# A change to a kernel

A Trainium2 kernel in raw Bass. Each change is traced through the code before it is run; then its result is given, and at the end why.

## The inputs

From the reference program:

~~~python
D_MODEL = 1024
BATCH = 1
SEQ = 256
DEPTH = 1
CHUNK = 64
LEFT_CHUNKS = 8
BAND = LEFT_CHUNKS + 1
N_HEADS = 16
HEAD_DIM = 64
D_ATTN = N_HEADS * HEAD_DIM
MAX_REL = 128
D_RNN = D_MODEL
N_RG_BLOCKS = 16
RG_BLOCK = D_RNN // N_RG_BLOCKS
CONV_W = 4
RG_C = 8.0
D_FF = ((8 * D_MODEL // 3 + 255) // 256) * 256
IN_COLS = 3 * D_ATTN + 2 * D_RNN + 2 * D_MODEL
EPS = 1e-6
NEG_INF = -1e30
DEPTH_2 = 2
N_MIXERS = 2
DN_HEADS = 8
DN_HEAD_DIM = 128
DN_DIM = DN_HEADS * DN_HEAD_DIM
DN_CONV = 4
DN_CHUNK = 64
DN_IN = 4 * DN_DIM + 2 * DN_HEADS
MB_HEADS = 8
MB_HEAD_DIM = D_MODEL // MB_HEADS
MB_DIM = MB_HEADS * MB_HEAD_DIM
MB_BLOCK = 256
MB_TOPK = 3
MB_QCHUNK = 16
D_FF_2 = 4 * D_MODEL
RMS_EPS = 1e-6
N_DN_LAYERS = (DEPTH_2 + 1) // 2
N_MB_LAYERS = DEPTH_2 // 2
_drawn_inputs = setup_inputs
def setup_inputs(seed=0):
    out = dict(first_inputs(seed))
    for name, value in second_inputs(seed + 1).items():
        if name != "x":
            out[name + "_2"] = value
    return out
def setup_inputs(seed=0):
    import zlib
    import numpy as np
    out = dict(_drawn_inputs(seed))
    spreads = {}
    factors = {'b_merge': 32.961,
     'conv_b': 2.708,
     'b_rg_r': 59.542,
     'b_rg_i': 39.567,
     'mix_norm_g_2': 2.701,
     'dn_out_norm_g_2': 5.394,
     'final_norm_g_2': 7.711,
     'mlp_norm_g_2': 8.0}
    for name, (base, spread) in spreads.items():
        noise = np.random.default_rng([zlib.crc32(name.encode()), seed]).standard_normal(out[name].shape)
        drawn = base * np.exp(spread * noise) if base else spread * noise
        out[name] = __import__('jax').numpy.asarray(drawn.astype(out[name].dtype))
    for name, factor in factors.items():
        out[name] = (out[name] * factor).astype(out[name].dtype)
    return out
~~~

## The kernel

This version passes the check below. Parts that the changes do not touch are left out, as marked.

~~~python
from contextlib import ExitStack
import concourse.bass as bass
from concourse import mybir
F32 = mybir.dt.float32
F32R = mybir.dt.float32r
ALU = mybir.AluOpType
ACT = mybir.ActivationFunctionType
AX_X = mybir.AxisListType.X
P = 128
D = 1024
TOK = 256
KB = D // P
TT = TOK // P
# ... lines 14 to 16 left out
KROWS = CW // D
# ... lines 18 to 20 left out
EPS = 1e-6
# ... lines 22 to 37 left out
        self.name, self.first, self.n = name, first, n
# ... lines 39 to 46 left out
        self.seg, self.j, self.i = seg, j, i
        self.base = seg.first + j
# ... lines 49 to 62 left out
def steps(eng, seg, body, head=0, tail=0):
    for j in range(head):
        body(Step(seg, j, None))
    turns = (seg.n - head - tail) // SLOTS
    at = head
    if turns >= 2:
        with eng.Fori(0, turns, 1) as i:
            for j in range(SLOTS):
                body(Step(seg, head + j, i))
        at += turns * SLOTS
    for j in range(at, seg.n):
        body(Step(seg, j, None))
class Chain:
# ... lines 76 to 81 left out
    def wait(self, eng, n=None):
        eng.wait_ge(self.sem, self.n if n is None else n)
def build(nc, a):
    seg = plan()
    K1 = 1024
    base = -(-nc.sbuf_base // 64) * 64
    def sb(name, shape, dt, kib):
        return nc.alloc_sbuf_tensor_at(name, shape, dt, offset=base + int(kib * K1) // 32 * 32)
    RC = sb("RC", [P, 4], F32, 111.3)
# ... lines 91 to 93 left out
    Z = 111.75
# ... lines 95 to 102 left out
    IDENT = sb("IDENT", [P, P], F32, 105)
    ONES = sb("ONES", [P, P], F32, 105.5)
    NALI = sb("NALI", [P, TOK], F32, 106)
# ... lines 106 to 109 left out
    EPSC = sb("EPSC", [P, 1], F32, 109.5)
# ... lines 111 to 119 left out
    GC = sb("GC", [P, 16], F32, 110.8)
    EGC = sb("EGC", [P, 16], F32, 110.9)
    BETA = sb("BETA", [P, 16], F32, 111)
    BEG = sb("BEG", [P, 8], F32, 111.1)
    LAST = sb("LAST", [P, 8], F32, 111.2)
# ... lines 125 to 142 left out
    HH = sb("HH", [P, 32, TOK], F32R, Z + 0)
    HL = sb("HL", [P, 32, TOK], F32R, Z + 32)
    SG = sb("SG", [P, SLOTS, 512], F32, Z + 64)
    HP = sb("HP", [P, SLOTS, 512], F32, Z + 70)
    UQ = sb("UQ", [P, 24, TOK + 3], F32, Z + 0)
# ... lines 148 to 157 stand in the diff
    LM = sb("LM", [P, 7, P], F32, Z + 91.5)
    SQK = sb("SQK", [P, KB, TOK], F32, Z + 64.5)
    TAP2 = sb("TAP2", [P, 2, TOK], F32, Z + 80.5)
    TX = sb("TX", [P, 8, P], F32, Z + 0)
    TY = sb("TY", [P, 16, P], F32, Z + 8)
# ... lines 163 to 165 left out
    VB = sb("VB", [P, 16, P], F32, 96)
    KD = sb("KD", [P, 8, P], F32, Z + 40.5)
# ... lines 168 to 171 left out
    OD = sb("OD", [P, KB, TOK], F32, Z + 16)
    DOH = sb("DOH", [P, KB, TOK], F32R, Z + 32.5)
    DOL = sb("DOL", [P, KB, TOK], F32R, Z + 8)
    OSQ = sb("OSQ", [P, KB, TOK], F32, Z + 56.5)
# ... lines 176 to 182 left out
    with ExitStack() as ctx:
        PS = ctx.enter_context(nc.psum_tensor("PS", [P, 8, 512], F32))
        def sem(name):
            return ctx.enter_context(nc.semaphore(name))
        raw_in = [sem(f"raw_in{s}") for s in range(SLOTS)]
        x_in = [sem(f"x_in{p}") for p in range(4)]
        piece_in = [sem(f"piece_in{p}") for p in range(6)]
        hi_done = sem("hi_done")
# ... lines 191 to 205 stand in the diff
        block = ctx.enter_context(nc.Block())
        def cols(w, c0, n=NCOL):
            return w.rearrange("(k p) n -> p k n", p=P)[:, :, bass.ds(c0, n)]
        def rows(w, r0):
            return w.rearrange("(k p) n -> p k n", p=P)[:, bass.ds(r0, KROWS), :]
        def source(name, rel):
            if name in ("xr", "qk", "v", "gr", "gab"):
                first = {"xr": 3072, "qk": 0, "v": 2048, "gr": 4096, "gab": 5120}[name]
# ... lines 214 to 273 left out
        def split_hi(act, st, ahead="next"):
# ... lines 275 to 281 left out
            act.activation(WH[:, k], RAW[:, k], ACT.Copy).then_inc(hi_done, 1)
        def split_lo(dve, st, ahead="next"):
# ... lines 284 to 288 left out
            dve.tensor_tensor(WL[:, k], RAW[:, k], WH[:, k].bitcast(F32), ALU.subtract).then_inc(lo_done, 1)
        def product(pe, out, wh, wl, xh, xl, start, stop):
            pe.matmul(out, wh, xh, start=start, stop=False, skip_group_check=True)
            pe.matmul(out, wh, xl, start=False, stop=False, skip_group_check=True)
            return pe.matmul(out, wl, xh, start=False, stop=stop, skip_group_check=True)
        def bank_free(pe, st):
            if st.i is not None or st.base >= SLOTS:
                pe.wait_ge(freed[st.slot], st.uses(-SLOTS))
        def order_of(pieces):
# ... lines 298 to 309 stand in the diff
                    pe.wait_ge(pieces[0], pieces[1] + k // 2 + 1)
                out = PS[:, st.slot, b * TOK:(b + 1) * TOK]
                part = slice(b * P, b * P + P)
                first = k == 0 and (pieces is None or b == 0)
                if tokens_out:
                    mm = product_t(pe, out, xh[:, k, part], xl[:, k, part], h[:, k], l[:, k], first, k == KB - 1)
                else:
                    mm = product(pe, out, h[:, k, part], l[:, k, part], xh[:, k], xl[:, k], first, k == KB - 1)
            mm.then_inc(mm_done, 1)
# ... lines 319 to 324 left out
        def multiply_wide(pe, st, pieces=None, between=None):
# ... lines 326 to 329 left out
            for n, (b, k) in enumerate(order_of(pieces)):
                if n == KB and between:
                    between()
                if pieces is not None and b == 0 and k % 2 == 0:
                    pe.wait_ge(pieces[0], pieces[1] + k // 2 + 1)
# ... lines 335 to 345 left out
        def multiply_rows(pe, st, ready):
# ... lines 347 to 350 left out
            first = st.i is None and st.j == 0
# ... lines 352 to 355 left out
            for k, b in order:
                xh = HH[:, bass.ds(st.rel * KROWS + k, 1), :].rearrange("p k t -> p (k t)")
                xl = HL[:, bass.ds(st.rel * KROWS + k, 1), :].rearrange("p k t -> p (k t)")
# ... lines 359 to 523 left out
        def attn_shift(dve, ch, n):
            moba = n >= 8
            dve.wait_ge(s_.scored, n + 1)
            for e, (h, *_) in enumerate(heads(n)):
                for t, w in ((0, P), (1, TOK)):
                    cols_ = slice(P * t, P * t + w)
                    if moba:
                        bias, out = NALI[:, TOK - w:TOK], dict(in0=NALI[:, TOK - w:TOK], in1=PS[:, 3 + e, cols_])
# ... lines 532 to 536 left out
            for e in range(2):
                for t, w in ((0, P), (1, TOK)):
                    ch.wait(dve, ch.n - 3)
                    ch(dve.tensor_reduce(out=NMX[:, 2 * e + t:2 * e + t + 1], in_=PR[:, e, P * t:P * t + w],
                                         axis=AX_X, op=ALU.max))
# ... lines 542 to 573 left out
        def attn_pv(pe, n):
# ... lines 575 to 579 left out
            for e, (_, _, _, vc, out) in enumerate(heads(n)):
                pt = turned_to(n)
                first, past, own = (queries(pt[:, e, P * b:P * b + P], n) for b in range(3))
# ... lines 583 to 590 left out
        def attn_oh(act, n):
            act.wait_ge(s_.pv_done, n + 1)
            b, ps = out_blocks(n)
            act.activation(OH[:, b], ps, ACT.Copy).then_inc(s_.oh_done, 1)
        def attn_ol(dve, n):
            dve.wait_ge(s_.oh_done, n + 1)
            b, ps = out_blocks(n)
            dve.tensor_tensor(OL[:, b], ps, OH[:, b].bitcast(F32), ALU.subtract).then_inc(s_.ol_done, 1)
        LEVELS = 6
        STEPS = 4 * LEVELS
        def halves(ap, n):
            w = 1 << (1 + n // 4)
            both = ap.rearrange("p s (b two w) -> p s b two w", two=2, w=w)
            return both[:, :, :, 0], both[:, :, :, 1]
        def packed(ap, n, systems_):
            w = 1 << (1 + n // 4)
# ... lines 607 to 615 stand in the diff
            return ap.rearrange("p (c t) -> p c t", c=2)
        def bank(st):
            return two(PS[:, st.slot, :])
        @block.sync
        def _(sp):
# ... lines 621 to 626 left out
            sp.wait_ge(s_.ext_ready, 1)
            sp.dma_start(ext_dram, EXT[:]).then_inc(s_.ext_out, 16)
            sp.wait_ge(s_.wri_zero, 1)
            sp.wait_ge(s_.pool, 2)
            for r, w in enumerate(("w_rg_r", "w_rg_i")):
                for e in range(2):
                    sp.dma_start(WRI[64 * e:64 * e + 64, r, :, 64 * e:64 * e + 64],
                                 a[w].rearrange("(j e) d f -> e d j f", e=2)[e]).then_inc(s_.wri_in, 16)
# ... lines 635 to 642 left out
        def _(pool):
# ... lines 644 to 650 left out
            pool.affine_select(out=IDENT[:], in_=IDENT[:], compare_op=ALU.not_equal, fill=1.0, base=0,
                               pattern=[[-1, P]], channel_multiplier=1).then_inc(s_.const, 1)
# ... lines 653 to 660 left out
            pool.affine_select(out=NALI[:], in_=NALI[:], compare_op=ALU.is_ge, fill=NEG, base=P,
                               pattern=[[-1, TOK]], channel_multiplier=1).then_inc(s_.const, 1)
# ... lines 663 to 691 left out
            pc.wait(pool)
# ... lines 693 to 697 left out
            for p in range(4):
                pool.wait_ge(s_.scanned, 2 * p + 2)
                blk = slice(2 * p, 2 * p + 2)
                pool.tensor_tensor(XN[:, blk], XN[:, blk], GR[:, blk], ALU.mult).then_inc(s_.hs_ready, 1)
# ... lines 702 to 705 left out
            pc(pool.memset(LM[:], 1.0))
            pc.wait(pool)
            pc(pool.affine_select(out=TRI[:], in_=TRI[:], compare_op=ALU.is_ge, fill=0.0, base=0,
                                  pattern=[[1, P]], channel_multiplier=-1))
            pc(pool.affine_select(out=NEGL[:], in_=NEGL[:], compare_op=ALU.is_gt, fill=NEG, base=0,
# ... lines 711 to 720 stand in the diff
                m = LM[:, l].rearrange("p (b c) -> p b c", c=w)
                pc(pool.affine_select(out=m, in_=m, compare_op=ALU.is_ge, fill=0.0, base=0,
                                      pattern=[[-w, P // w], [0, w]], channel_multiplier=1))
                pc.wait(pool)
                pc(pool.affine_select(out=m, in_=m, compare_op=ALU.is_ge, fill=0.0, base=w - 1,
                                      pattern=[[w, P // w], [0, w]], channel_multiplier=-1))
            norm_add(pool, pc, 1)
            add_rows(pool, seg["fo"])
            pool.wait_ge(mm_done, seg["fo"].first + seg["fo"].n)
            pc.wait(pool)
            pool.memset(UQ[:, :, 0:3], 0.0).then_inc(s_.uq_zero, 1)
            def last_tap(st):
# ... lines 733 to 740 left out
                pool.tensor_tensor(y, y, TAP2[:], ALU.add).then_inc(s_.tapped, 1)
            steps(pool, seg["dq"], lambda st: last_tap(st) if st.i is not None or st.j else None, head=3, tail=3)
            last_tap(Step(seg["dq"], seg["dq"].n, None))
            pool.wait_ge(s_.gc_done, 1)
            for g in range(4):
                r = slice(4 * g, 4 * g + 4)
                by = GC[:, r, None].to_broadcast([P, 4, P])
# ... lines 748 to 763 stand in the diff
                    ins = pool.tensor_copy(packed(AMF[(n // 4) % 2][:, 2 * g + e], n, 2), halves(pair(AM, n, e), n)[0])
                ins.then_inc(s_.amf_out, 1)
            pool.wait_ge(s_.amf_out, STEPS)
            pool.wait_ge(s_.rh_ready, 1)
            pool.wait_ge(s_.xl_ready, 12)
            pool.wait_ge(s_.ba_done, 1)
            pc(pool.tensor_tensor(H[:], H[:], RH[:, None, :].to_broadcast([P, KB, TOK]), ALU.mult))
            pc.wait(pool)
            pool.tensor_tensor(H[:], H[:], VEC[:, fg:fg + KB, None].to_broadcast([P, KB, TOK]), ALU.mult).then_inc(s_.h2, 1)
            pool.wait_ge(s_.zs_done, 4)
            pool.tensor_scalar(ZS[:], ZS[:], vec("dn_out_norm_g_2", 0), 1.0, ALU.mult, ALU.mult).then_inc(s_.zg_done, 1)
# ... lines 775 to 779 left out
        def hidden_hi(act, st, width, back=1):
            k = slot_of(st, -back)
            act.activation(hid(HH, st, width, back), HP[:, k, 0:width * TOK].rearrange("p (c t) -> p c t", c=width),
                           ACT.Copy).then_inc(s_.hh_done, 1)
        def hid(t, st, width, back):
            return t[:, bass.ds(st.rel_at(-back) * width, width), :]
        def hidden_lo(dve, st, width, earlier, back=1):
# ... lines 787 to 802 left out
        def _(act):
# ... lines 804 to 926 left out
            def tap0(st):
                for b in range(2):
                    blk = st.rel_at(-1) * 2 + b
                    act.activation(QKV[:, bass.ds(blk, 1), :], UQ[:, bass.ds(blk, 1), 0:TOK], ACT.Copy,
                                   scale=vec("dn_conv_w_2", blk)).then_inc(s_.tap0, 1)
            def silu(st):
                blk = QKV[:, bass.ds(st.rel_at(-3) * 2, 2), :]
                act.activation(blk, blk, ACT.Silu).then_inc(s_.silu_done, 1)
            def dq(st):
# ... lines 936 to 938 left out
                if st.i is None and st.j == 1:
                    act.wait_ge(s_.ba_done, 1)
                    for c in range(TT):
                        act.activation(BETA[:, 8 * c:8 * c + 8], PS[:, 3, 256 + 16 * c:264 + 16 * c], ACT.Sigmoid,
                                       scale=RC[:, c:c + 1]).then_inc(s_.beta_done, 1)
# ... lines 944 to 946 left out
                if st.i is None and st.j == 2:
                    act.wait_ge(s_.gc_done, 1)
                    act.activation(EGC[:], GC[:], ACT.Exp).then_inc(s_.sm_ready, 1)
# ... lines 950 to 957 left out
            for st in (Step(seg["dz"], j, None) for j in range(4)):
# ... lines 959 to 963 left out
                if st.j == 0:
                    act.activation(SQK[:], QKV[:, 8:16], ACT.Square).then_inc(s_.l2sq, 1)
                if st.j == 1:
                    act.activation(XN[:], QKV[:, 0:8], ACT.Square).then_inc(s_.l2sq, 1)
                if st.j <= 2:
                    act.wait_ge(s_.tapped, q.local(-3))
                    silu(q)
                if st.j >= 2:
                    for g in (2 * st.j - 4, 2 * st.j - 3):
# ... lines 973 to 990 stand in the diff
                    ins = act.activation(packed(YF[:, 2 * (n % 4) + e], n, 2), halves(pair(TY, n, e), n)[0], ACT.Copy)
                ins.then_inc(s_.yf_out, 1)
            pack_y(0)
            for n in range(STEPS):
# ... lines 995 to 997 left out
                act.wait_ge(s_.x_done, n + 1)
                if n >= 4:
                    act.wait_ge(s_.q_done, n - 3)
                act.activation(TX[:, 2 * g:2 * g + 2], two(PS[:, 2 + n % 2, 0:TOK]), ACT.Copy).then_inc(s_.x_out, 1)
# ... lines 1002 to 1015 stand in the diff
                def up(st):
                    split_hi(act, st)
                    if st.i is None and st.j == 1:
                        norm_root(act, 3 + 2 * layer)
# ... lines 1020 to 1046 left out
        def _(dve):
# ... lines 1048 to 1165 left out
            for st in (Step(seg["ro"], j, None) for j in range(4)):
                blk = slice(2 * st.j, 2 * st.j + 2)
# ... lines 1168 to 1189 left out
            def gated(st):
# ... lines 1191 to 1209 left out
            def taps(st):
                for t in range(2):
                    for b in range(2):
                        blk = st.rel_at(-1) * 2 + b
# ... lines 1214 to 1223 left out
            def dq(st):
# ... lines 1225 to 1227 left out
                if st.i is None and st.j == 1:
# ... lines 1229 to 1236 left out
                    ch.wait(dve)
                    dve.tensor_scalar(GT[:], GT[:], -1.0, None, ALU.mult).then_inc(s_.g_ready, 1)
                if st.i is None and st.j == 2:
                    dve.wait_ge(s_.gc_sum, 1)
                    dve.tensor_copy(GC[:], PS[:, 3, 320:336]).then_inc(s_.gc_done, 1)
                    dve.wait_ge(s_.sm_ready, 4)
# ... lines 1243 to 1250 left out
            def four(b):
                return PS[:, b, :].rearrange("p (n i) -> p n i", n=4)
            def exponents(g):
                r = slice(4 * g, 4 * g + 4)
# ... lines 1255 to 1302 stand in the diff
                if n >= 4:
                    dve.wait_ge(s_.q_done, n - 3)
                dve.tensor_tensor(P1[:, 2 * g:2 * g + 2], two(PS[:, n % 2, 0:TOK]),
                                  LM[:, 1 + n // 4, None, :].to_broadcast([P, 2, P]), ALU.mult).then_inc(s_.p1_out, 1)
            def take_off(n):
                g = n % 4
                upper = halves(TY[:, 4 * g:4 * g + 4], n)[1]
                dve.wait_ge(s_.q_done, n + 1)
                dve.tensor_tensor(upper, upper, packed(PS[:, 4 + n % 2, 0:TOK], n, 4), ALU.subtract).then_inc(s_.ty_out, 1)
            def read_turned(n):
# ... lines 1313 to 1330 stand in the diff
                dve.tensor_copy(VN[:, 4 * g:4 * g + 4], four(6 + g)).then_inc(s_.vn0_out, 1)
            for g in range(2):
                dve.wait_ge(s_.s_done, g + 1)
                dve.tensor_copy(ST[:, 4 * g:4 * g + 4], four(2 + g)).then_inc(s_.s_out, 1)
# ... lines 1335 to 1359 stand in the diff
                def square(st):
                    split_lo(dve, st)
                    if st.i is None and st.j == 2:
                        norm_scale(dve, ch, 3 + 2 * layer)
# ... lines 1364 to 1404 left out
        def _(pe):
            def times_x(m, tokens_out=False):
                def body(st):
                    if st.i is not None:
                        return multiply(pe, st, XH, XL, None, tokens_out)
                    multiply(pe, st, XH, XL, None if st.j else (s_.xl_ready, 4 * m), tokens_out,
                             between=lambda: norm_point(pe, m, 2 * st.j))
                    norm_point(pe, m, 2 * st.j + 1)
                return body
            def times_x_wide(m):
                def body(st):
                    if st.i is not None:
                        return multiply_wide(pe, st)
                    multiply_wide(pe, st, None if st.j else (s_.xl_ready, 4 * m),
                                  between=lambda: norm_point(pe, m, 2 * st.j))
# ... lines 1420 to 1456 left out
            steps(pe, seg["ao"], lambda st: multiply(pe, st, OH, OL))
            steps(pe, seg["ro"], lambda st: multiply(pe, st, XH, XL, (s_.y_done, 0) if st.j == 0 else None))
            steps(pe, seg["wo"], lambda st: multiply(pe, st, OH, OL, (s_.ml_done, 0) if st.j == 0 else None))
            steps(pe, seg["fi"], times_x_wide(1), head=3)
            rows_banks_free(pe, seg["fi"])
# ... lines 1462 to 1467 stand in the diff
                return mm
            def decay_rows(g):
                if g >= 2:
                    pe.wait_ge(s_.b_read, g - 1)
                pe.wait_ge(s_.gc_done, 1)
                rows_of(GC, 4 * g, 6 + g % 2).then_inc(s_.b_done, 1)
            def dq(st):
# ... lines 1475 to 1480 left out
                if st.i is None and st.j == 1:
                    for c in range(TT):
                        for k in range(KB):
                            mm = pe.matmul(PS[:, 3, 256 + 16 * c:384 + 16 * c].rearrange("p (r e) -> p r e", e=16),
                                           H[:, k, c * P:(c + 1) * P], WBA[:, k, None, :].to_broadcast([P, KB, 16]),
                                           start=(k == 0), stop=(k == KB - 1))
                    mm.then_inc(s_.ba_done, 1)
                if st.i is None and st.j == 2:
                    pe.wait_ge(s_.g_ready, 1)
                    pe.matmul(PS[:, 3, 320:336], TRI[:], GT[:], start=True, stop=True).then_inc(s_.gc_sum, 1)
            steps(pe, seg["dq"], dq, head=3, tail=3)
            for st in (Step(seg["dz"], j, None) for j in range(4)):
# ... lines 1493 to 1542 stand in the diff
            def level_p1(n):
                pe.wait_ge(s_.ty_out, n + 1)
# ... lines 1545 to 1552 stand in the diff
                mm.then_inc(s_.p1_done, 1)
            def level_q(n):
                pe.wait_ge(s_.p1_out, n + 1)
                pe.wait_ge(s_.x_out, n + 1)
# ... lines 1557 to 1564 stand in the diff
                mm.then_inc(s_.q_done, 1)
            def turn(u):
# ... lines 1567 to 1576 stand in the diff
                mm.then_inc(s_.tr_done, 1)
            for n in range(STEPS + 2):
                if n < STEPS:
                    level_p1(n)
# ... lines 1581 to 1591 stand in the diff
                mm.then_inc(s_.vn0, 1)
            for g in range(2):
                pe.wait_ge(s_.ty_out, 4 + 20 + g + 3)
                for e in range(4):
                    n = 4 * g + e
                    mm = pe.matmul(four(g)[:, e], KBT[:, n], TY[:, 8 + n], start=True, stop=True)
                mm.then_inc(s_.w_done, 1)
            for g in range(2):
                pe.wait_ge(s_.vn0_out, g + 1)
                pe.wait_ge(s_.x_out, STEPS)
                for e in range(4):
                    n = 4 * g + e
                    mm = pe.matmul(four(2 + g)[:, e], KD[:, n], VN[:, n], start=True, stop=True)
                mm.then_inc(s_.s_done, 1)
            for g in range(2):
                pe.wait_ge(s_.s_out, g + 1)
                pe.wait_ge(s_.w_out, g + 1)
                for e in range(4):
                    n = 4 * g + e
# ... lines 1611 to 1617 stand in the diff
                    out = PS[:, OB[u], e * TOK:(e + 1) * TOK]
                    pe.matmul(out[:, 0:P], VN[:, h], AT[:, h], start=True, stop=True, skip_group_check=True)
# ... lines 1620 to 1639 stand in the diff
                rows_banks_free(pe, seg[f"u{layer}"])
                steps(pe, w, lambda st: multiply_rows(pe, st, st.local(HBASE[f"u{layer}"])), head=1, tail=1)
            mlp(0)
            pe.wait_ge(s_.const, 3)
            for t in range(12):
                st = moba_step(t)
                multiply(pe, st, XH, XL, None if t else (s_.xl_ready, 16), tokens_out=t >= 8,
                         between=lambda: norm_point(pe, 4, 2 * t))
# ... lines 1648 to 1695 left out
~~~

## The check

Each version is built for the chip and then run in the instruction-level simulator with its race detector on. The run must end, and the outputs must be finite and agree with the reference within bounds. A version can fail by a data race, a semaphore race, a deadlock, NaN or inf, wrong values, a read of memory that it has not written, or a refusal by the build. The simulator fills memory that was never written with NaN and refuses most reads of bytes that still belong to an earlier tile.

## Change 1, to the kernel above

~~~diff
--- before.py
+++ after.py
@@ -148,10 +148,15 @@
     QKV = sb("QKV", [P, 24, TOK], F32, Z + 24.5)
     ZS = sb("ZS", [P, KB, TOK], F32, Z + 48.5)
     AM = sb("AM", [P, 16, P], F32, Z + 56.5)
-    CM = sb("CM", [P, 16, P], F32, Z + 64.5)
     AT = sb("AT", [P, 16, P], F32, Z + 72.5)
-    RNC = sb("RNC", [P, 32], F32, Z + 82.5)
-    RNS = sb("RNS", [P, 32], F32, Z + 82.75)
+    RNC = sb("RNC", [P, 16], F32, Z + 82.5)
+    RNS = sb("RNS", [P, 16], F32, Z + 82.6)
+    RK2 = sb("RK2", [P, 16], F32, Z + 82.7)
+    RK = sb("RK", [P, 16], F32, Z + 82.8)
+    BRK2 = sb("BRK2", [P, 16], F32, Z + 82.9)
+    BRK = sb("BRK", [P, 16], F32, Z + 83)
+    RNQ = sb("RNQ", [P, 16], F32, Z + 83.1)
+    ODD = sb("ODD", [P, 1], F32, 111.7)
     TRI = sb("TRI", [P, P], F32, Z + 90)
     NEGL = sb("NEGL", [P, P], F32, Z + 90.5)
     NEGU = sb("NEGU", [P, P], F32, Z + 91)
@@ -191,15 +196,15 @@
         lo_done = sem("lo_done")
         mm_done = sem("mm_done")
         freed = [sem(f"freed{s}") for s in range(SLOTS)]
-        names = """rows_scaled vec_in wri_in kq_done tr_done on2 tab_in ext_ready ext_out bias_in row_in out_done const wri_zero
+        names = """rows_scaled vec_in wri_in tr_done on2 tab_in ext_ready ext_out bias_in row_in out_done const wri_zero
           bias_masked sq_done sq_added sum_done sd_done second_in rc_ready
           rows_ready rh_ready xh_ready xl_ready rows_done h4 h2 prep gab_done sg_in zs_done xout scored
           shifted exped scaled turned pt_ready pv_done oh_done ol_done conv_done rg_done gates_done th_done
           ea_done mu_ready rt_done ri_done scanned gl_done hs_ready yh_done y_done mix_ready mh_done ml_done
           dve pool sg_done hp_done hh_done hl_done tap0 tap1 tap2 tap3 tapped silu_done ba_done beta_done
-          ey_done g_ready gc_sum gc_done sm_ready l2sq l2sum l2sd rnc unit_rows l2done b_done b_read dt_ready
-          d_done ab_done gk_done a_done at_done ct_done vt_out c_done p1_done p1_out q_done x_done x_out
-          amf_out yf_out ty_out zg_done vn0 vn0_out s_done s_out w_done w_out vn1 vn1_out o_done o_out osq osum osd
+          ey_done g_ready gc_sum gc_done sm_ready l2sq l2sum l2sd rnc brk rnq ty_even b_done b_read dt_ready
+          d_done ab_done gk_done a_done ct_done vt_out p1_done p1_out q_done x_done x_out
+          amf_out yf_out ty_out zg_done vn0 vn0_out s_done s_out w_done w_out vn1 vn1_out o_done o_out osq osum ostat osd
           orows gated uq_zero yy oo low_out hi_piece lo_piece sp_ready""".split()
         s = {n: sem(n) for n in names}
         s_ = type("Sems", (), s)
@@ -298,12 +303,14 @@
             if pieces is None:
                 return [(b, k) for b in range(2) for k in range(KB)]
             return [(b, k) for p in range(0, KB, 2) for b in range(2) for k in (p, p + 1)]
-        def multiply(pe, st, xh, xl, pieces=None, tokens_out=False, between=None):
+        def multiply(pe, st, xh, xl, pieces=None, tokens_out=False, between=None, beside=None):
             pe.wait_ge(lo_done, st.count())
             bank_free(pe, st)
             h = WH[:, st.slot].rearrange("p (k n) -> p k n", k=KB)
             l = WL[:, st.slot].rearrange("p (k n) -> p k n", k=KB)
             for n, (b, k) in enumerate(order_of(pieces)):
+                if n == 4 and beside:
+                    beside()
                 if n == KB and between:
                     between()
                 if pieces is not None and b == 0 and k % 2 == 0:
@@ -607,9 +614,10 @@
             return ap.rearrange("p (s b w) -> p s b w", s=systems_, w=w)
         def pair(t, n, e):
             return t[:, 4 * (n % 4) + 2 * e:4 * (n % 4) + 2 * e + 2]
-        UB = (3, 4, 6, 7, 0, 1, 2, 5)
+        UB = (6, 7, 3, 4)
         OB = (6, 7, 0, 1)
-        RB = (2, 3, 5, 6)
+        RB = (2, 3, 4, 5)
+        TURNS = 14
         def moba_step(t):
             return Step(seg["mq"], t, None) if t < 8 else Step(seg["mv"], t - 8, None)
         def two(ap):
@@ -711,10 +719,13 @@
                                   pattern=[[-1, P]], channel_multiplier=1))
             pc(pool.affine_select(out=NEGU[:], in_=NEGU[:], compare_op=ALU.is_ge, fill=NEG, base=0,
                                   pattern=[[1, P]], channel_multiplier=-1))
-            m = LM[:, 0].rearrange("p (b two) -> p b two", two=2)
-            pc(pool.memset(m[:, :, 1], 0.0))
+            first = LM[:, 0, 0:P // 2]
+            pc(pool.memset(first, 0.0))
             pc.wait(pool)
-            pc(pool.affine_select(out=m[:, :, 0], in_=m[:, :, 0], compare_op=ALU.is_equal, fill=0.0, base=-1,
+            pc(pool.affine_select(out=first, in_=first, compare_op=ALU.not_equal, fill=1.0, base=-1,
+                                  pattern=[[-2, P // 2]], channel_multiplier=1))
+            pc.wait(pool)
+            pc(pool.affine_select(out=first, in_=first, compare_op=ALU.not_equal, fill=-1.0, base=0,
                                   pattern=[[-2, P // 2]], channel_multiplier=1))
             for l in range(1, 7):
                 w = 1 << l
@@ -748,16 +759,15 @@
                 pool.wait_ge(s_.b_read, g + 1)
                 pool.tensor_tensor(AM[:, r], AM[:, r], by, ALU.add).then_inc(s_.dt_ready, 1)
                 pool.tensor_tensor(AT[:, r], AT[:, r], by, ALU.subtract).then_inc(s_.dt_ready, 1)
+            pool.wait_ge(s_.brk, 1)
             for g in range(4):
                 am = AM[:, 4 * g:4 * g + 4]
                 pool.wait_ge(s_.d_done, 2 * g + 1)
-                pool.tensor_tensor(am, am, BETA[:, 4 * g:4 * g + 4, None].to_broadcast([P, 4, P]), ALU.mult).then_inc(s_.ab_done, 1)
-            for g in range(4):
-                pool.wait_ge(s_.a_done, g + 1)
-                pool.tensor_tensor(CM[:, 4 * g:4 * g + 4], AM[:, 4 * g:4 * g + 4],
-                                   LM[:, 0, None, :].to_broadcast([P, 4, P]), ALU.mult).then_inc(s_.c_done, 1)
+                pool.tensor_tensor(am, am, BRK2[:, 4 * g:4 * g + 4, None].to_broadcast([P, 4, P]), ALU.mult).then_inc(s_.ab_done, 1)
             for n in range(STEPS):
                 g = n % 4
+                if n < 4:
+                    pool.wait_ge(s_.a_done, g + 1)
                 if n >= 8:
                     pool.wait_ge(s_.p1_done, n - 7)
                 for e in range(2):
@@ -973,18 +983,18 @@
                         for t, d in enumerate((AM, AT)):
                             act.wait_ge(s_.dt_ready, 2 * g + t + 1)
                             act.activation(d[:, 4 * g:4 * g + 4], d[:, 4 * g:4 * g + 4], ACT.Exp).then_inc(s_.d_done, 1)
-            for u in range(2):
-                act.wait_ge(s_.l2sum, u + 1)
-                act.activation(RNS[:, 16 * u:16 * u + 16], PS[:, 4 + u, 0:16], ACT.Sqrt, bias=EPSC[:]).then_inc(s_.l2sd, 1)
+            odd_even = TY[:].rearrange("p n (i two) -> p n i two", two=2)
+            act.activation(odd_even[:, :, :, 0], IDENT[:].rearrange("p (i two) -> p i two", two=2)[:, None, :, 0]
+                           .to_broadcast([P, 16, P // 2]), ACT.Copy).then_inc(s_.ty_even, 1)
+            act.wait_ge(s_.brk, 1)
+            act.activation(RK[:], RK2[:], ACT.Sqrt).then_inc(s_.l2sd, 1)
             for j in range(4):
                 zs = ZS[:, 2 * j:2 * j + 2]
                 st = Step(seg["dz"], j, None)
                 act.wait_ge(freed[st.slot], st.uses())
                 act.activation(zs, zs, ACT.Silu).then_inc(s_.zs_done, 1)
             def pack_y(n):
-                if n < 4:
-                    act.wait_ge(s_.ct_done, 4)
-                else:
+                if n >= 4:
                     act.wait_ge(s_.x_done, n - 3)
                 act.wait_ge(s_.ty_out, n + 1)
                 for e in range(2):
@@ -1002,14 +1012,26 @@
             for g in range(2):
                 act.wait_ge(s_.w_done, g + 1)
                 act.activation(NW[:, 4 * g:4 * g + 4], PS[:, g, :].rearrange("p (n i) -> p n i", n=4), ACT.Copy, scale=-1.0).then_inc(s_.w_out, 1)
-            for u in range(4):
-                act.wait_ge(s_.o_out, u + 1)
-                act.activation(OSQ[:, 2 * u:2 * u + 2], OD[:, 2 * u:2 * u + 2], ACT.Square).then_inc(s_.osq, 1)
-            act.wait_ge(s_.osum, 1)
-            act.activation(RNS[:, 0:16], PS[:, 4, 0:16], ACT.Sqrt, bias=EPSC[:], scale=1.0 / P).then_inc(s_.osd, 1)
-            for u in range(4):
+            def head_squares(u):
+                act.wait_ge(s_.o_done, u + 1)
+                act.activation(OSQ[:, 2 * u:2 * u + 2], two(PS[:, OB[u], :]), ACT.Square).then_inc(s_.osq, 1)
+            def head_roots(v):
+                r = slice(8 * v, 8 * v + 8)
+                act.wait_ge(s_.ostat, v + 1)
+                act.activation(RNS[:, r], RNS[:, r], ACT.Sqrt).then_inc(s_.osd, 1)
+            def head_high(u):
                 act.wait_ge(s_.on2, u + 1)
                 act.activation(DOH[:, 2 * u:2 * u + 2], OD[:, 2 * u:2 * u + 2], ACT.Copy).then_inc(s_.oo, 1)
+            head_squares(0)
+            head_squares(1)
+            head_roots(0)
+            head_squares(2)
+            head_squares(3)
+            head_high(0)
+            head_high(1)
+            head_roots(1)
+            head_high(2)
+            head_high(3)
             residual("do", 3)
             def mlp(layer):
                 sq = squares_ready(HBASE[f"u{layer}"])
@@ -1255,48 +1277,60 @@
                 dve.wait_ge(s_.b_done, g + 1)
                 ch(dve.tensor_tensor(AM[:, r], NEGL[:, None, :].to_broadcast([P, 4, P]), four(6 + g % 2), ALU.subtract))
                 dve.tensor_tensor(AT[:, r], NEGU[:, None, :].to_broadcast([P, 4, P]), four(6 + g % 2), ALU.add).then_inc(s_.b_read, 1)
+            def key_norms():
+                dve.wait_ge(s_.l2sum, 1)
+                ch(dve.tensor_scalar(RK2[:], PS[:, 4, 0:16], EPS, None, ALU.add))
+                ch.wait(dve)
+                ch(dve.reciprocal(RK2[:], RK2[:]))
+                ch.wait(dve)
+                ch(dve.tensor_tensor(BEG[:], BEG[:], RK2[:, 8:16], ALU.mult))
+                dve.tensor_tensor(BRK2[:], BETA[:], RK2[:], ALU.mult).then_inc(s_.brk, 1)
+            def query_norms():
+                odd = LM[:, 0, 0:P // 2]
+                ch(dve.tensor_reduce(out=ODD[:], in_=odd, axis=AX_X, op=ALU.add))
+                ch.wait(dve)
+                ch(dve.tensor_scalar(ODD[:], ODD[:], 0.5, 0.5, ALU.mult, ALU.add))
+                dve.wait_ge(s_.l2sum, 2)
+                dve.tensor_scalar(RNQ[:], PS[:, 5, 0:16], EPS * P, EPS * EPS * P, ALU.mult, ALU.add).then_inc(s_.rnq, 1)
+            def key_products(g):
+                r = slice(4 * g, 4 * g + 4)
+                if g < 2:
+                    dve.wait_ge(s_.d_done, 2 * g + 2)
+                    ch(dve.tensor_copy(LAST[:, r], AT[:, r, P - 1:P].rearrange("p n i -> p (n i)")))
+                dve.wait_ge(s_.gk_done, g + 1)
+                dve.wait_ge(s_.ab_done, g + 1)
+                dve.tensor_tensor(AM[:, r], AM[:, r], four(UB[g]), ALU.mult).then_inc(s_.a_done, 1)
             steps(dve, seg["dq"], dq, head=3, tail=3)
             for st in (Step(seg["dz"], j, None) for j in range(4)):
                 split_lo(dve, st)
                 if st.j == 0:
                     taps(Step(seg["dq"], seg["dq"].n, None))
+                if st.j == 2:
+                    query_norms()
+                if st.j == 3:
+                    for g in range(4):
+                        key_products(g)
                 dve.wait_ge(mm_done, st.count())
                 dve.tensor_tensor(ZS[:, 2 * st.j:2 * st.j + 2], bank(st), by_rows(2), ALU.mult).then_inc(freed[st.slot], 1)
                 if st.j < 2:
                     exponents(st.j + 2)
-            for u in range(2):
-                dve.wait_ge(s_.l2sd, u + 1)
-                dve.reciprocal(RNC[:, 16 * u:16 * u + 16], RNS[:, 16 * u:16 * u + 16]).then_inc(s_.rnc, 1)
+                if st.j == 1:
+                    key_norms()
             def systems(block_, g):
                 b = block_ + 4 * (g % 2)
                 return QKV[:, b:b + 4, (g // 2) * P:(g // 2) * P + P]
-            for u in range(8):
-                dve.wait_ge(s_.unit_rows, u + 1)
-                t = systems(8 if u < 4 else 0, u % 4)
-                dve.scalar_tensor_tensor(out=t, in0=t, scalar=1.0 if u < 4 else P ** -0.5, in1=four(UB[u]), op0=ALU.mult,
-                                         op1=ALU.mult).then_inc(s_.l2done, 1)
+            odd_columns = TY[:].rearrange("p n (i two) -> p n i two", two=2)[:, :, :, 1]
+            ch.wait(dve)
+            dve.wait_ge(s_.ty_even, 1)
             for g in range(4):
-                r = slice(4 * g, 4 * g + 4)
-                dve.wait_ge(s_.gk_done, g + 1)
-                dve.wait_ge(s_.ab_done, g + 1)
-                dve.tensor_tensor(AM[:, r], AM[:, r], four(UB[g]), ALU.mult).then_inc(s_.a_done, 1)
-            def attention(g):
-                r = slice(4 * g, 4 * g + 4)
-                dve.wait_ge(s_.d_done, 2 * g + 2)
-                if g < 2:
-                    ch(dve.tensor_copy(LAST[:, r], AT[:, r, P - 1:P].rearrange("p n i -> p (n i)")))
-                    ch.wait(dve)
-                dve.wait_ge(s_.kq_done, g + 1)
-                dve.tensor_tensor(AT[:, r], AT[:, r], four(UB[4 + g]), ALU.mult).then_inc(s_.at_done, 1)
-            ident4 = IDENT[:, None, :].to_broadcast([P, 4, P])
-            attention(0)
-            attention(1)
-            for g in range(4):
-                r = slice(4 * g, 4 * g + 4)
-                if g in (1, 2):
-                    attention(g + 1)
                 dve.wait_ge(s_.ct_done, g + 1)
-                dve.tensor_tensor(TY[:, r], ident4, four(UB[g]), ALU.subtract).then_inc(s_.ty_out, 1)
+                dve.scalar_tensor_tensor(out=odd_columns[:, 4 * g:4 * g + 4],
+                                         in0=four(UB[g]).rearrange("p n (i two) -> p n i two", two=2)[:, :, :, 1],
+                                         scalar=ODD[:], in1=LM[:, 0, None, 0:P // 2].to_broadcast([P, 4, P // 2]),
+                                         op0=ALU.add, op1=ALU.mult).then_inc(s_.ty_out, 1)
+            dve.wait_ge(s_.l2sd, 1)
+            ch(dve.tensor_tensor(BRK[:], BETA[:], RK[:], ALU.mult))
+            ch.wait(dve)
             def mask_product(n):
                 g = n % 4
                 dve.wait_ge(s_.p1_done, n + 1)
@@ -1313,18 +1347,21 @@
                 r = slice(4 * (n % 4), 4 * (n % 4) + 4)
                 dve.wait_ge(s_.tr_done, n + 1)
                 if n < 8:
-                    out, by = (VB[:, r], BETA[:, r]) if n < 4 else (KD[:, r], LAST[:, r]) if n < 6 else \
+                    out, by = (VB[:, r], BRK[:, r]) if n < 4 else (KD[:, r], LAST[:, r]) if n < 6 else \
                         (KBT[:, 4 * (n - 6):4 * (n - 6) + 4], BEG[:, 4 * (n - 6):4 * (n - 6) + 4])
                     dve.tensor_tensor(out, four(6 + n % 2), per_head(by), ALU.mult).then_inc(s_.vt_out, 1)
+                elif n < 12:
+                    dve.wait_ge(s_.d_done, 2 * (n - 8) + 2)
+                    dve.tensor_tensor(AT[:, r], AT[:, r], four(6 + n % 2), ALU.mult).then_inc(s_.vt_out, 1)
                 else:
-                    q = systems(0, n - 6)
+                    q = systems(0, n - 10)
                     dve.tensor_tensor(q, q, four(6 + n % 2), ALU.mult).then_inc(s_.vt_out, 1)
             for n in range(STEPS + 2):
                 if n < STEPS:
                     mask_product(n)
                 if n >= 2:
                     take_off(n - 2)
-                if n < 10:
+                if n < TURNS:
                     read_turned(n)
             for g in range(2):
                 dve.wait_ge(s_.vn0, g + 1)
@@ -1335,25 +1372,47 @@
             for g in range(2):
                 dve.wait_ge(s_.vn1, g + 1)
                 dve.tensor_copy(VN[:, 8 + 4 * g:12 + 4 * g], four(4 + g)).then_inc(s_.vn1_out, 1)
-            for u in range(4):
+            dve.wait_ge(s_.zg_done, 1)
+            def head_gated(u):
+                blk = slice(2 * u, 2 * u + 2)
                 dve.wait_ge(s_.o_done, u + 1)
-                dve.tensor_copy(OD[:, 2 * u:2 * u + 2], two(PS[:, OB[u], :])).then_inc(s_.o_out, 1)
-            dve.wait_ge(s_.zg_done, 1)
-            for u in range(4):
-                blk = slice(2 * u, 2 * u + 2)
-                dve.wait_ge(s_.osq, u + 1)
-                dve.tensor_tensor(OD[:, blk], OD[:, blk], ZS[:, blk], ALU.mult).then_inc(s_.gated, 1)
-            dve.wait_ge(s_.osd, 1)
-            dve.reciprocal(RNC[:, 0:16], RNS[:, 0:16]).then_inc(s_.rnc, 1)
-            for u in range(4):
+                dve.tensor_tensor(OD[:, blk], ZS[:, blk], two(PS[:, OB[u], :]), ALU.mult).then_inc(s_.gated, 1)
+            def head_stats(v):
+                h = slice(4 * v, 4 * v + 4)
+                dve.wait_ge(s_.osum, 2 * v + 2)
+                dve.scalar_tensor_tensor(out=RNS[:, 8 * v:8 * v + 8].rearrange("p (h c) -> p h c", c=TT),
+                                         in0=PS[:, 4 + v, 0:8].rearrange("p (h c) -> p h c", c=TT), scalar=1.0 / P,
+                                         in1=RNQ[:].rearrange("p (c h) -> p h c", c=TT)[:, h],
+                                         op0=ALU.mult, op1=ALU.add).then_inc(s_.ostat, 1)
+            def head_inverse(v):
+                r = slice(8 * v, 8 * v + 8)
+                dve.wait_ge(s_.osd, v + 1)
+                dve.reciprocal(RNC[:, r], RNS[:, r]).then_inc(s_.rnc, 1)
+            def head_normed(u):
                 blk = slice(2 * u, 2 * u + 2)
                 dve.wait_ge(s_.gated, u + 1)
                 dve.wait_ge(s_.orows, u + 1)
                 dve.tensor_tensor(OD[:, blk], OD[:, blk], two(PS[:, RB[u], :]), ALU.mult).then_inc(s_.on2, 1)
-            for u in range(4):
+            def head_low(u):
                 blk = slice(2 * u, 2 * u + 2)
                 dve.wait_ge(s_.oo, u + 1)
                 dve.tensor_tensor(DOL[:, blk], OD[:, blk], DOH[:, blk].bitcast(F32), ALU.subtract).then_inc(s_.yy, 1)
+            head_gated(0)
+            head_gated(1)
+            head_stats(0)
+            head_inverse(0)
+            head_gated(2)
+            head_normed(0)
+            head_gated(3)
+            head_low(0)
+            head_normed(1)
+            head_stats(1)
+            head_inverse(1)
+            head_low(1)
+            head_normed(2)
+            head_normed(3)
+            head_low(2)
+            head_low(3)
             dve.wait_ge(s_.h2, 1)
             residual("do", 3)
             def mlp(layer):
@@ -1462,6 +1521,8 @@
             steps(pe, seg["fo"], lambda st: multiply_rows(pe, st, st.local(0, 2)), head=1, tail=1)
             def four(b):
                 return PS[:, b, :].rearrange("p (n i) -> p n i", n=4)
+            def tok(block_, n):
+                return QKV[:, block_ + n % 8, (n // 8) * P:(n // 8) * P + P]
             def rows_of(t, first, b):
                 for e in range(4):
                     mm = pe.transpose(four(b)[:, e], t[:, first + e:first + e + 1].to_broadcast([P, P]), IDENT[:])
@@ -1493,50 +1554,35 @@
                 multiply(pe, st, XH, XL)
                 if st.j == 0:
                     decay_rows(3)
-                if st.j in (1, 2):
-                    u = st.j - 1
+                if st.j < 2:
+                    u = st.j
                     pe.wait_ge(s_.l2sq, u + 1)
                     for n in range(16):
                         sq = (SQK, XN)[u][:, n % 8, (n // 8) * P:(n // 8) * P + P]
                         mm = pe.matmul(PS[:, 4 + u, n:n + P], sq, ONES[:], start=True, stop=True)
                     mm.then_inc(s_.l2sum, 1)
-            def tok(block_, n):
-                return QKV[:, block_ + n % 8, (n // 8) * P:(n // 8) * P + P]
+                if st.j == 2:
+                    pe.wait_ge(s_.b_read, 4)
+                    pe.wait_ge(s_.brk, 1)
+                    for g in range(4):
+                        for e in range(4):
+                            n = 4 * g + e
+                            mm = pe.matmul(four(UB[g])[:, e], tok(8, n), tok(8, n), start=True, stop=True)
+                        mm.then_inc(s_.gk_done, 1)
             for g in range(4):
-                pe.wait_ge(s_.rnc, 1)
-                pe.wait_ge(s_.dt_ready, 8)
-                rows_of(RNC, 4 * g, UB[g]).then_inc(s_.unit_rows, 1)
+                pe.wait_ge(s_.a_done, g + 1)
+                for e in range(4):
+                    mm = pe.transpose(four(UB[g])[:, e], AM[:, 4 * g + e], IDENT[:])
+                mm.then_inc(s_.ct_done, 1)
             for k in range(SLOTS):
                 pe.wait_ge(freed[k], uses_upto(seg["dz"], k))
-            for g in range(4):
-                pe.wait_ge(s_.rnc, 2)
-                rows_of(RNC, 16 + 4 * g, UB[4 + g]).then_inc(s_.unit_rows, 1)
-            for g in range(4):
-                pe.wait_ge(s_.l2done, g + 1)
-                for e in range(4):
-                    n = 4 * g + e
-                    mm = pe.matmul(four(UB[g])[:, e], tok(8, n), tok(8, n), start=True, stop=True)
-                mm.then_inc(s_.gk_done, 1)
-            def turn_c(g):
-                pe.wait_ge(s_.c_done, g + 1)
-                for e in range(4):
-                    mm = pe.transpose(four(UB[g])[:, e], CM[:, 4 * g + e], IDENT[:])
-                mm.then_inc(s_.ct_done, 1)
-            for g in range(4):
-                pe.wait_ge(s_.l2done, g + 5)
-                for e in range(4):
-                    n = 4 * g + e
-                    mm = pe.matmul(four(UB[4 + g])[:, e], tok(8, n), tok(0, n), start=True, stop=True)
-                mm.then_inc(s_.kq_done, 1)
-                if g:
-                    turn_c(g - 1)
-            turn_c(3)
+            pe.wait_ge(s_.rnq, 1)
             def level_x(n):
                 pe.wait_ge(s_.yf_out, n + 1)
                 if n >= 2:
                     pe.wait_ge(s_.x_out, n - 1)
-                else:
-                    pe.wait_ge(s_.at_done, 3)
+                elif n == 1:
+                    pe.wait_ge(s_.ty_out, 3)
                 for e in range(2):
                     mm = pe.transpose(PS[:, 2 + n % 2, P * e:P * e + P], YF[:, 2 * (n % 4) + e], IDENT[:])
                 mm.then_inc(s_.x_done, 1)
@@ -1545,8 +1591,6 @@
                 pe.wait_ge(s_.amf_out, n + 1)
                 if n >= 2:
                     pe.wait_ge(s_.p1_out, n - 1)
-                else:
-                    pe.wait_ge(s_.at_done, 2)
                 for e in range(2):
                     out = packed(PS[:, n % 2, P * e:P * e + P], n, 2)
                     mm = pe.matmul(out, AMF[(n // 4) % 2][:, 2 * (n % 4) + e], halves(pair(TY, n, e), n)[1], start=True, stop=True)
@@ -1557,8 +1601,7 @@
                 if n >= 2:
                     pe.wait_ge(s_.ty_out, n + 3)
                 else:
-                    pe.wait_ge(s_.ty_out, 2)
-                    pe.wait_ge(s_.at_done, 4)
+                    pe.wait_ge(s_.ty_out, 4)
                 for e in range(2):
                     i = 2 * (n % 4) + e
                     mm = pe.matmul(PS[:, 4 + n % 2, P * e:P * e + P], TX[:, i], P1[:, i], start=True, stop=True)
@@ -1567,10 +1610,15 @@
                 if u >= 2:
                     pe.wait_ge(s_.vt_out, u - 1)
                 else:
-                    pe.wait_ge(s_.ty_out, 3 + u)
+                    pe.wait_ge(s_.ty_out, 1 + u)
+                if u >= 12:
+                    pe.wait_ge(s_.sm_ready, 4)
+                    return rows_of(EGC, 4 * (u - 10), 6 + u % 2).then_inc(s_.tr_done, 1)
                 if u >= 8:
-                    pe.wait_ge(s_.sm_ready, 4)
-                    return rows_of(EGC, 4 * (u - 6), 6 + u % 2).then_inc(s_.tr_done, 1)
+                    for e in range(4):
+                        n = 4 * (u - 8) + e
+                        mm = pe.matmul(four(6 + u % 2)[:, e], tok(8, n), tok(0, n), start=True, stop=True)
+                    return mm.then_inc(s_.tr_done, 1)
                 for e in range(4):
                     n = 4 * (u % 4) + e
                     mm = pe.transpose(four(6 + u % 2)[:, e], tok(16 if u < 4 else 8, n), IDENT[:])
@@ -1581,11 +1629,11 @@
                     level_x(n)
                 if n >= 2:
                     level_q(n - 2)
-                if n < 10:
+                if n < TURNS:
                     turn(n)
             for g in range(2):
                 pe.wait_ge(s_.ty_out, 4 + 20 + g + 1)
-                pe.wait_ge(s_.vt_out, 10)
+                pe.wait_ge(s_.vt_out, TURNS)
                 for e in range(4):
                     n = 4 * g + e
                     mm = pe.matmul(four(6 + g)[:, e], TY[:, n], VB[:, n], start=True, stop=True)
@@ -1611,7 +1659,7 @@
                     pe.matmul(four(4 + g)[:, e], TY[:, 8 + n], VB[:, 8 + n], start=True, stop=False, skip_group_check=True)
                     mm = pe.matmul(four(4 + g)[:, e], NW[:, n], ST[:, n], start=False, stop=True, skip_group_check=True)
                 mm.then_inc(s_.vn1, 1)
-            for u in range(4):
+            def head_out(u):
                 pe.wait_ge(s_.vn1_out, u // 2 + 1)
                 for e in range(2):
                     h = 2 * u + e
@@ -1620,20 +1668,35 @@
                     pe.matmul(out[:, P:TOK], VN[:, 8 + h], AT[:, 8 + h], start=True, stop=False, skip_group_check=True)
                     mm = pe.matmul(out[:, P:TOK], ST[:, h], QKV[:, h, P:TOK], start=False, stop=True, skip_group_check=True)
                 mm.then_inc(s_.o_done, 1)
-            for u in range(4):
+            def head_sums(u):
                 pe.wait_ge(s_.osq, u + 1)
-                for h in (2 * u, 2 * u + 1):
+                for e in range(2):
                     for c in range(TT):
-                        mm = pe.matmul(PS[:, 4, 2 * h + c:2 * h + c + P], OSQ[:, h, c * P:(c + 1) * P], ONES[:], start=True, stop=True)
-            mm.then_inc(s_.osum, 1)
-            pe.wait_ge(s_.rnc, 3)
-            for u in range(4):
+                        at_ = 4 * (u % 2) + 2 * e + c
+                        mm = pe.matmul(PS[:, 4 + u // 2, at_:at_ + P], OSQ[:, 2 * u + e, c * P:(c + 1) * P], ONES[:], start=True, stop=True)
+                mm.then_inc(s_.osum, 1)
+            def head_rows(u):
+                pe.wait_ge(s_.rnc, u // 2 + 1)
                 for e in range(2):
                     for c in range(TT):
                         at_, n = e * TOK + c * P, 4 * u + 2 * e + c
                         mm = pe.transpose(PS[:, RB[u], at_:at_ + P], RNC[:, n:n + 1].to_broadcast([P, P]), IDENT[:])
                 mm.then_inc(s_.orows, 1)
-            steps(pe, seg["do"], lambda st: multiply(pe, st, DOH, DOL, (s_.yy, 0) if st.j == 0 else None))
+            def last_rows():
+                head_rows(2)
+                head_rows(3)
+            head_out(0)
+            head_out(1)
+            head_sums(0)
+            head_sums(1)
+            head_out(2)
+            head_out(3)
+            head_rows(0)
+            head_rows(1)
+            head_sums(2)
+            head_sums(3)
+            steps(pe, seg["do"], lambda st: multiply(pe, st, DOH, DOL, None if st.j else (s_.yy, 0),
+                                                     beside=None if st.j else last_rows))
             def mlp(layer):
                 steps(pe, seg[f"u{layer}"], times_x_wide(3 + 2 * layer), head=3)
                 w = seg[f"w{layer}"]
~~~

### Trace

1. Hunks in order.
- H1: CM dropped; RNC, RNS shrink to 16 columns; new RK2, RK, BRK2, BRK, RNQ at Z+82.7 to Z+83.1, ODD at 111.7.
- H2: semaphores added: brk, rnq, ty_even, ostat; removed: kq_done, unit_rows, l2done, at_done, c_done.
- H3: `multiply` gains `beside`, called at n == 4.
- H4: UB = (6, 7, 3, 4), RB = (2, 3, 4, 5), TURNS = 14.
- H5: pool builds a +1/-1 mask in `LM[:, 0, 0:64]`.
- H6: pool scales AM by BRK2 after brk; CM loop gone; a_done wait moves into the AMF loop.
- H7: ACT writes the even columns of TY, RK = Sqrt(RK2); ct_done wait leaves `pack_y`.
- H8: ACT squares straight from `PS[:, OB[u], :]`; head_roots, head_high.
- H9: DVE key_norms, query_norms, key_products, odd columns of TY, BRK.
- H10: read_turned with 14 turns.
- H11: DVE head_gated reads `PS[:, OB[u], :]`; head_stats, inverse, normed, low.
- H12: `tok` moves up.
- H13 to H17: PE l2 sums one step earlier, gk products in dz step 2, transposes of AM, level and turn waits.
- H18, H19: PE head_out, head_sums, head_rows interleaved; `last_rows` beside the first `do` step.

2. SBUF addresses. Each [P,16] fp32 tile is 64 bytes. With Z = 111.75: RNC 194.25 KiB = 198912; RNS 194.35 gives 199014, floored to 199008; RK2 199104; RK 199200; BRK2 199296; BRK 199424; RNQ 199520. Gaps are at least 96 bytes, so they are disjoint. TAP2 ends at Z+82.5, where RNC starts. ODD: 114380 floored to 114368, ends at 114372, below Z at 114432. Lines 91 to 93 are left out, so neighbours of ODD are not visible.

3. Does TY overlap live data? TY spans Z+8 to Z+16, inside UQ (Z to Z+24.3). ACT writes TY after its dz loop, behind `act.wait_ge(s_.tapped, q.local(-3))` and the dt_ready waits. The tapped count covers the taps that read UQ; the exact argument depends on left-out lines. DVE's odd-column write waits `ty_even`, so ACT's write of the tile precedes it.

4. brk chain. dz step 0 on PE: multiply, `decay_rows(3)`, wait l2sq 1, sums into bank 4, l2sum = 1. DVE step 1: `key_norms` waits l2sum 1, reads `PS[:, 4, 0:16]`, chains through `ch.wait`, and increments brk on the BRK2 write. PE step 1 writes bank 5, l2sum = 2. PE step 2 waits `b_read` 4 (exponents(3), DVE step 1) and `brk` 1 before overwriting banks 6, 7, 3, 4. Bank 4 is thus free, as brk follows the RK2 read through `ch.wait`. No cycle: DVE step 1 needs only mm_done of step 1 and l2sum 1.

5. key_products, DVE step 3, g = 0..3: waits gk_done g+1 and ab_done g+1. ab_done needs brk and d_done 2g+1; ACT produces d_done 1..4 at st.j = 2 and 5..8 at st.j = 3, from dt_ready. None of these needs DVE beyond step 1 on the printed lines. PE transposes into UB[g] after `a_done` g+1; DVE reads after `ct_done` g+1. Bank 5 is next written by level_q(1), behind `pe.wait_ge(s_.rnq, 1)`.

6. Level waits. ty_out 1..4 are the odd-column writes reading banks 6, 7, 3, 4. turn(0) writes bank 6 after ty_out 1, turn(1) bank 7 after ty_out 2. level_x(1) writes bank 3 after `ty_out, 3`. level_q(0) writes bank 4 after `ty_out, 4`. level_x(0) writes bank 2 and level_p1 banks 0, 1 after the `freed` waits. All four match the new UB.

7. Turns. u = 8..11 read `tok(8, n)`, `tok(0, n)` for n = 0..15; u = 12, 13 give `rows_of(EGC, 8)` and `(EGC, 12)`. read_turned(12) scales `systems(0, 2)`: QKV blocks 0..3, tokens 128..255, which turn(10) reads (n = 8..11). tr_done 13 comes from a later PE instruction; the Trainium skill's page "PSUM — Partial Sum Buffer" states that matmuls start and complete in program order. That orders the read before the write. vt_out reaches 14 = TURNS.

8. Head outputs: who reads bank OB[u] after `o_done`? Before the change one engine did: DVE copied the bank to OD, incremented `o_out`, and ACT squared OD in SBUF after `act.wait_ge(s_.o_out, u + 1)`. After the change, for u = 0, bank 6:
- PE: `mm.then_inc(s_.o_done, 1)`, o_done = 1.
- ACT: `act.wait_ge(s_.o_done, u + 1)`, then `act.activation(OSQ[...], two(PS[:, OB[u], :]), ACT.Square)`: all 128 partitions, all 512 columns of bank 6.
- DVE: `dve.wait_ge(s_.o_done, u + 1)`, then `dve.tensor_tensor(OD[:, blk], ZS[:, blk], two(PS[:, OB[u], :]), ALU.mult)`: the same bank.

Does any wait order the two reads? `head_squares` waits only on o_done; the old `o_out` wait is removed. `head_gated` waits on o_done, with `zg_done` ahead of it; the old `dve.wait_ge(s_.osq, u + 1)` is removed. zg_done comes from pool and depends on zs_done and h2, both independent of osq. ACT's preceding work is the w_out copies, DVE's the vn1_out copies; neither waits on the other's read. Both engines are released by the same increment. The same skill page states that ScalarE and VectorE on one bank and quadrant at once raise `PSUM_COLLISION`, reads against reads included, and that colliding readers get wrong data. The pair is unordered: a PSUM bank conflict on bank 6, and again on bank 7 for u = 1.

9. u = 2, bank 0: ACT runs `head_squares(2)` after `head_roots(0)`; DVE runs `head_gated(2)` after `head_inverse(0)`, which waits osd 1. That orders DVE after head_roots(0) only, not after head_squares(2). u = 3, bank 1: head_gated(3) follows head_normed(0), waiting orows 1, which PE issues without waiting for osq 4. Both stay unordered too.

10. Rest of the tail, for deadlock. PE: out 0, 1; sums 0, 1 (osq 1, 2; bank 4, columns 0..134, osum = 2); out 2, 3; rows 0, 1 wait rnc 1. rnc is now incremented only by head_inverse, so 1 and 2 are the right counts. DVE stats(0) waits osum 2, ACT roots(0) gives osd 1, rnc = 1. sums 2, 3 write bank 5, osum = 4; stats(1), osd 2, rnc 2. In `do` step 0, pieces wait yy 1 at n = 0, and `last_rows` runs at n = 4 before the yy 2 wait; it needs rnc 2, which DVE reaches before `head_low(1)`. rows 2, 3 overwrite banks 4, 5 after rnc 2, which follows both stats reads. No cycle.

11. The bank of `do` step 0 is `st.slot`; `plan()` is left out, so whether it meets bank 0, 1 or 2 while head reads are pending cannot be formed here. Any fault there comes after step 8.

12. Operands. Each new DVE op has one PSUM tensor input; pool touches no PSUM; `reciprocal` runs on DVE and Sqrt on ACT. LAST now holds undisturbed AT values, and AT's scaling at n = 8..11 follows the DVE `ch.wait` after BRK. BRK is written before read_turned(0) with `ch.wait(dve)` between.

13. Weighing. Steps 2 to 7 and 10 to 12 close on printed waits or rest on left-out lines. Step 8 is present on every schedule: no semaphore path joins ACT's and DVE's reads of bank 6 after o_done = 1. The forecast is a failure by PSUM bank conflict between `head_squares(0)` and `head_gated(0)`, repeated for banks 7, 0 and 1, met before any comparison of values.

Verdict before the run: it fails with a data race (chance of passing: 10 in 100).

### Result

The version failed with a data race.

~~~text
PsumBankConflict: PSUM bank conflict (core 0): Activation READ(PS) and the earlier DVE READ(PS) both use PSUM bank 6, partitions 0-31, and nothing orders them: the earlier instruction is DVE instruction #611 and engine Activation is only synchronized with DVE instructions through #609.
Prior Instruction I-3873 : DVE TensorTensor wait:S[o_done]>=1 out=[dt.float32@OD_135_set:[[2048, 128], [1, 512]]] in=[dt.float32@ZS_106_set:[[2048, 128], [1, 512]], dt.float32@PS_set+3072:[[4096, 128], [1, 512]]] op=AluOpType.mult  update:S[gated]++1
Current Instruction I-2072 : ACT Activation wait:S[o_done]>=1 out=[dt.float32@OSQ_138_set:[[2048, 128], [1, 512]]] in=[dt.float32@PS_set+3072:[[4096, 128], [1, 512]], 0, 1, 0] func=ActivationFunctionType.Square  update:S[osq]++1
~~~

## Trying a fix

Step 8 found this: bank 6 is `PS[:, OB[0], :]`. DVE #611, `head_gated(0)`, and the Activation Square of `head_squares(0)` both wait only for `o_done` 1, and Activation is synchronized with DVE only through #609. Banks 7, 0 and 1 need the same `osq` wait.

~~~diff
--- before.py
+++ after.py
@@ -1377,4 +1377,5 @@
                 blk = slice(2 * u, 2 * u + 2)
                 dve.wait_ge(s_.o_done, u + 1)
+                dve.wait_ge(s_.osq, u + 1)
                 dve.tensor_tensor(OD[:, blk], ZS[:, blk], two(PS[:, OB[u], :]), ALU.mult).then_inc(s_.gated, 1)
             def head_stats(v):
~~~

Each `head_gated(u)` now follows the Square that raises `osq` to u + 1, in all four banks. No cycle appears: squares 0 and 1 need only `o_done`, and squares 2 and 3 also need `ostat` 1, which `head_stats(0)` raises before `head_gated(2)`. `head_high(0)` comes after all squares. The later tail, the `do` banks and the reworked norm arithmetic were not reached by the failing run, so a hidden fault remains possible but looks unlikely. Chance of passing: 87 in 100.

The patched version passed the check.

The passing run confirms that `osq` orders the two reads and that the tail after them finishes with agreeing values; the patched version was not run on a chip. This is a cure that gives up only the overlap of the two reads of a bank. The wait for `o_done` in `head_gated` is now redundant, since the Square has already waited for it. No run tested banks 7, 0 and 1 alone. Of the reworked norm arithmetic that the try calls not reached, `key_norms` stands before `head_gated(0)` in DVE's program and had run; only the comparison of its values was not reached.

## Why change 1 failed

The deciding rule is in the Trainium skill's page "PSUM — Partial Sum Buffer": two engines on one bank and quadrant at once collide, reads against reads included. Before the change only DVE read the bank, copying it to `OD`; ACT squared `OD` in SBUF after `o_out`.

A chip would be harmed: by that page, overlapping reads raise `PSUM_COLLISION` (status 1004) and mostly return wrong data, and both engines here are released by the same increment (not run on a chip).

The trace in hindsight. Step 8 decided it, and the recounts of steps 2 and 10 hold. Two side remarks are false, without touching the verdict. Step 4's "DVE step 1 needs only mm_done of step 1 and l2sum 1" leaves out `dve.wait_ge(s_.b_done, g + 1)` in `exponents(3)`, which PE meets with `decay_rows(3)` in its step 0, so there is still no cycle. Step 12's "Each new DVE op has one PSUM tensor input" should say at most one: `dve.reciprocal(RK2[:], RK2[:])` has none. Steps 3, 5 and 11, and the neighbours of `ODD` in step 2, rested on left-out lines; the patched version keeps what they examined, and the check found no fault there. The conflicts of step 9 on banks 0 and 1 were not run separately; the same `osq` wait orders them in the patched version.

To carry over. When a change removes a PSUM-to-SBUF copy and lets ScalarE and VectorE each read the PSUM bank directly, check that some chain of waits makes one read start after the other has completed, wherever the two touch the same bank and quadrant. A direct wait on the other reader's completion semaphore is one way; waits on the producer's semaphore alone leave the two reads unordered.
